# A change to a kernel

A Trainium2 kernel in raw Bass. Each change is traced through the code before it is run; then its result is given, and at the end why.

## The inputs

From the reference program:

~~~python
D_MODEL = 1024
BATCH = 1
SEQ = 256
DEPTH = 2
CHUNK = 64
Q_BLOCK = 128
MEM_LEN = 256
BRANCH_W = D_MODEL // 2
HEAD_DIM = 64
D_RNN = BRANCH_W
RNN_BLOCKS = 8
RNN_BLOCK_W = D_RNN // RNN_BLOCKS
CONV_W = 4
RG_C = 8.0
DSA_HEADS = BRANCH_W // HEAD_DIM
DSA_LATENT = 128
IDX_HEADS = 8
IDX_DIM = 64
TOPK_MAX = 256
FOX_HEADS = BRANCH_W // HEAD_DIM
MEM_HEADS = 4
MEM_HEAD_DIM = 128
NUM_BUCKETS = 32
MAX_DISTANCE = 128
D_FF = 2816
N_BRANCH = 3
EPS = 1e-6
NEG = -1e30
IN_SPLITS = (D_RNN, D_RNN,
             DSA_HEADS * HEAD_DIM, DSA_LATENT, IDX_HEADS * IDX_DIM, IDX_DIM, IDX_HEADS,
             FOX_HEADS * HEAD_DIM, FOX_HEADS * HEAD_DIM, FOX_HEADS * HEAD_DIM, FOX_HEADS,
             D_MODEL, D_MODEL, D_MODEL)
D_IN = sum(IN_SPLITS)
kernel_name = 'hybrid_chunk_causal_rglru_dsa_fox_block'
~~~

The reference program's inputs, by name, type and shape:

~~~text
x: float32 [1, 256, 1024]
mem: float32 [1, 256, 1024]
ffn1_norm: float32 [2, 1024]
ffn1_w_gu: float32 [2, 1024, 5632]
ffn1_w_down: float32 [2, 2816, 1024]
mix_norm: float32 [2, 1024]
w_in: float32 [2, 1024, 6864]
conv_w: float32 [2, 4, 512]
conv_b: float32 [2, 512]
rg_wa: float32 [2, 8, 64, 64]
rg_ba: float32 [2, 512]
rg_wx: float32 [2, 8, 64, 64]
rg_bx: float32 [2, 512]
rg_lambda: float32 [2, 512]
kv_norm: float32 [2, 128]
w_uk: float32 [2, 8, 64, 128]
w_uv: float32 [2, 8, 128, 64]
forget_bias: float32 [2, 8]
w_branch: float32 [2, 3, 512, 1024]
w_out: float32 [2, 1024, 1024]
xattn_norm: float32 [2, 1024]
mem_norm: float32 [2, 1024]
w_mq: float32 [2, 1024, 512]
w_mkv: float32 [2, 1024, 1024]
w_mo: float32 [2, 512, 1024]
ffn2_norm: float32 [2, 1024]
ffn2_w_gu: float32 [2, 1024, 5632]
ffn2_w_down: float32 [2, 2816, 1024]
t5_bias: float32 [32, 8]
final_norm: float32 [1024]
~~~

## The kernel

This version passes the check below. Parts that the changes do not touch are left out, as marked.

~~~python
from contextlib import ExitStack
import numpy as np
import concourse.bass as bass
from concourse import mybir
F32 = mybir.dt.float32
F32R = mybir.dt.float32r
ACT = mybir.ActivationFunctionType
ALU = mybir.AluOpType
AX_X = mybir.AxisListType.X
P = 128
SEQ = 256
D = 1024
KT = D // P
TT = SEQ // P
DEPTH = 2
# ... lines 16 to 19 left out
BT = BW // P
# ... lines 21 to 23 left out
BLOCKS = ((0, 0), (1, 0), (0, 1), (1, 1))
LAST_BLOCKS = ((0, 0), (0, 1), (1, 0), (1, 1))
# ... lines 26 to 30 left out
CONV_W = 4
# ... lines 32 to 36 left out
UC = 2048
HALF = UC // 2
RING = 3
MISC = 208
# ... lines 41 to 49 left out
SUMS_OF = (4, 4, 2, 4, 4, 4)
# ... lines 51 to 66 left out
def qk_slots(s):
    if s % 2 == 0:
        return (0,) if s == 0 else ()
    return tuple(k for k in (s, s + 1) if k < STREAM)
def pv_pair(s):
    return (s - 3) // 2 if s % 2 and 3 <= s < STREAM + 3 else None
FFN_ORDER = [("tile", 0)]
for _i in range(PAIRS - 2):
    FFN_ORDER += [("tile", 2 * _i + 1), ("tile", 2 * _i + 2), ("down", _i)]
FFN_ORDER += [("tile", FT - 3), ("tile", FT - 2), ("tile", FT - 1), ("down", PAIRS - 2), ("down", PAIRS - 1)]
FFN_LOOP = PAIRS - 4
UP_LOADS = [sum(FFN_ORDER[e][0] == "tile" for e in range(c, RING * PAIRS, RING)) for c in range(RING)]
assert len(FFN_ORDER) == RING * PAIRS
class Plan:
    def __init__(self):
        self.units, self.jobs, self.bank, self.use = {}, {}, {}, {}
        self.uses = [0, 0, 0, 0]
        self.job_of = {}
        self.sum_no = {}
        self.last_sums = []
        self.turn = 0
        for st, n in (("ffn1", 0), ("ffn2", 3)):
            if st == "ffn2":
                self.mix()
            self.norm(n)
            for at, (kind, no) in enumerate(FFN_ORDER):
                self.units[(st, at)] = len(self.units)
                if kind == "tile":
                    for g in range(2):
                        self.job((st, no, g), 2 * (no % 2) + g)
                    self.job_of[(st, at)] = (st, no, 1)
                else:
                    self.sum((st, at), at == len(FFN_ORDER) - 1)
        assert len(self.units) % RING == 0
        self.sums = len(self.sum_no)
    def job(self, name, bank=None):
        if bank is None:
            bank = self.turn = (self.turn + 1) % 4
        self.jobs[name] = len(self.jobs)
        self.bank[name], self.use[name] = bank, self.uses[bank]
        self.uses[bank] += 1
    def acc_job(self, name):
        self.jobs[name] = len(self.jobs)
    def unit(self, name):
# ... lines 111 to 119 left out
    def w_unit(self, name):
        self.unit(name)
        if name[0] == "b":
            self.job((name, 0))
            self.job((name, 1))
            self.job_of[name] = (name, 1)
        else:
            self.job(name)
            self.job_of[name] = name
    def mix(self):
        self.norm(1, (0, 1))
        self.job("chan")
# ... lines 132 to 189 left out
PLAN = Plan()
# ... lines 191 to 207 left out
def block_kernel(nc, t, out):
    ctx = ExitStack()
    with ctx:
# ... lines 211 to 230 left out
        xr = at("xr", [P, BT, SEQ + CONV_W])
        gr = at("gr", [P, BT, SEQ])
# ... lines 233 to 244 left out
        act_hi, act_lo = act[:, 0, :, :], act[:, 1, :, :]
# ... lines 246 to 248 left out
        raw_hi, raw_lo = raw_act[:, 0, :, :], raw_act[:, 1, :, :]
# ... lines 250 to 258 left out
        qi = at("qi", [P, BT, SEQ])
        t5_score = at("t5_score", [P, 2, 2, SEQ], over="qc")
        vc = at("vc", [P, TT, BW])
        ki = at("ki", [P, SEQ])
        nat = at("nat", [P, TT, MISC], over="qc")
# ... lines 264 to 267 left out
        pt = at("pt", [P, 2, 2, 2, P])
# ... lines 269 to 289 left out
        ident = at("ident", [P, P])
        diag = at("diag", [P, TT, P])
        ones = at("ones", [P, P])
# ... lines 293 to 303 left out
        rstd = at("rstd", [P, TT])
        scaled_rstd = at("scaled_rstd", [P, TT])
# ... lines 306 to 315 left out
        work = ctx.enter_context(nc.psum_tensor("work", [P, 4, 512], F32))
# ... lines 317 to 320 left out
        def sem(name):
            return ctx.enter_context(nc.semaphore(name))
# ... lines 323 to 329 left out
        job_done = sem("job_done")
# ... lines 331 to 333 left out
        gains_landed = sem("gains_landed")
        first_gains_landed = sem("first_gains_landed")
        first_landed = [sem(f"first_landed{part}") for part in range(2)]
# ... lines 337 to 343 stand in the diff
        nt_scaled = sem("nt_scaled")
        row_done = sem("row_done")
        row_ready = sem("row_ready")
# ... lines 347 to 393 left out
        def wait_done(eng, l, name):
            eng.wait_ge(job_done, l * JOBS + PLAN.jobs[name] + 1)
        def wait_free(eng, l, name):
            b = PLAN.bank[name]
            eng.wait_ge(bank_free[b], l * PLAN.uses[b] + PLAN.use[name] + 1)
# ... lines 399 to 403 left out
        def wait_jobs(eng, l, evacuated, free=None):
# ... lines 405 to 413 left out
        def ps(name):
            return work[:, PLAN.bank[name], :]
# ... lines 416 to 425 left out
            return ps(("pv", j))[:, 0:2 * P].rearrange("p (a t) -> p a t", a=2)
# ... lines 427 to 430 left out
        def split_hi(eng, l, u, part, left, misc=False, up=None):
            slot, turn, u0 = u
            if part == 0:
                if up is not None:
                    eng.wait_ge(up_landed[slot], (l * (2 * UP_LOADS[slot]) + up + (slot != 0)) * 16)
                eng.wait_ge(landed[slot], (l * ROUNDS + turn + (slot != 0)) * 16)
# ... lines 437 to 439 left out
            kind = "misc" if misc else None
            eng.activation(halves(w_hi, slot, kind, part), halves(raw, slot, kind, part), ACT.Copy)\
               .then_inc(hi_ready, 1)
        def split_lo(eng, l, u, part, left=None, misc=False, up=None):
            slot, turn, u0 = u
            eng.wait_ge(hi_ready, l * (2 * UNITS) + u0 * 2 + part + 1)
            kind = "misc" if misc else None
            eng.tensor_tensor(halves(w_lo, slot, kind, part), halves(raw, slot, kind, part),
                              halves(w_hi, slot, kind, part).bitcast(F32), ALU.subtract).then_inc(lo_ready, 1)
# ... lines 449 to 460 left out
        def ffn_unit(st, at, i=0):
            base = PLAN.units[(st, 0)]
            return at % RING, i + (base + at) // RING, i * RING + (base + at)
        def up_of(st, at, i=0):
# ... lines 465 to 468 left out
        def wait_tile(eng, l, st, no, i=0):
            eng.wait_ge(job_done, l * JOBS + i * 4 + (PLAN.jobs[(st, no, 1)] + 1))
        def wait_gate(eng, l, st, no, i=0):
            eng.wait_ge(job_done, l * JOBS + i * 4 + (PLAN.jobs[(st, no, 0)] + 1))
        def wait_tile_bank(eng, l, st, no, g, more, i=0):
# ... lines 474 to 477 left out
        def splits(eng, split, l, name, parts=(0, 1)):
            u = PLAN.units[name] + RING
            misc = u == PLAN.units["misc"]
            first = PLAN.units[("ffn2", 0)]
# ... lines 482 to 486 left out
        def _(sp):
            def load(l, u, src, dst=None):
                slot, turn, u0 = u
# ... lines 490 to 495 left out
            def ffn(l, st, w_gu, w_down):
                gu = w_gu[bass.ds(l, 1)].rearrange("o (k p) (g n) -> p (o k) g n", p=P, g=2)
                dn = w_down[bass.ds(l, 1)].rearrange("o (f p) n -> p (o f) n", p=P)
                def step(at, i=0):
                    u = ffn_unit(st, at, i)
                    kind, no = FFN_ORDER[at]
# ... lines 502 to 540 left out
            for l in range(DEPTH):
# ... lines 542 to 580 left out
                ffn(l, "ffn2", t["ffn2_w_gu"], t["ffn2_w_down"])
            sp.wait_ge(x_ready, 16 * (DEPTH - 1) + 16)
# ... lines 583 to 591 left out
        def _(g):
            g.memset(ident[:], 0.0)
# ... lines 594 to 596 left out
            g.memset(ones[:], 1.0)
# ... lines 598 to 600 left out
            g.affine_select(out=ident[:], in_=ident[:], compare_op=ALU.not_equal, fill=1.0, base=0,
                            pattern=[[-1, P]], channel_multiplier=1)
            g.affine_select(out=causal[:, P:SEQ], in_=causal[:, P:SEQ], compare_op=ALU.is_ge, fill=NEG, base=0,
                            pattern=[[-1, P]], channel_multiplier=1)
# ... lines 605 to 611 stand in the diff
                    g.tensor_scalar(ms[:, tt:tt + 1], ssq[:, tt, 0:1], ssq[:, tt, 1:2], EPS, ALU.add, ALU.add)
                else:
# ... lines 614 to 625 stand in the diff
                g.tensor_tensor(heads, heads, causal[:, P:SEQ].unsqueeze(1).to_broadcast([P, 2, P]), ALU.subtract)\
                 .then_inc(causal_ready, 1)
            def bias_and_score(l, s):
# ... lines 629 to 638 left out
            for tt in range(TT):
                power(0, 0, tt)
            g.wait_ge(consts_landed, 32)
            for first, n, b in bucket_runs():
                g.tensor_copy(brow[:, first:first + n], tab[:, b:b + 1].to_broadcast([HEADS, n]))
            g.memset(brow[:, SEQ - 1 + P:SEQ + P], 0.0)
            g.drain()
            g.wait_ge(job_done, PLAN.jobs[("ffn1", 2 * T5_PAIR, 1)] + 1)
# ... lines 647 to 653 left out
                            bass.AP(tensor=rows_dram, offset=SEQ - 1 - P - ROWS * a,
                                    ap=[[SEQ + P - 1, ROWS], [ROWS * (SEQ + P), HEADS], [1, SEQ]]))\
                 .then_inc(t5_landed, 16)
# ... lines 657 to 663 stand in the diff
                        causal_bias(0)
                    g.wait_ge(ri_ready, l * STREAM + s + 1)
                    s_len = P * ((s % 8) // 4 + 1)
                    g.tensor_tensor(lg[:, s % 2, :, 0:s_len], lg[:, s % 2, :, 0:s_len],
                                    ri[:, s % 2, :].unsqueeze(2).to_broadcast([P, 2, s_len]), ALU.mult)\
                     .then_inc(p_ready, 1)
                    if 0 < s < 4:
                        causal_bias(s)
                    if 8 <= s + 1 < STREAM:
# ... lines 673 to 682 stand in the diff
                for b in blocks:
                    tt, nh = b // 2, b % 2
                    order = BLOCKS if l < DEPTH else LAST_BLOCKS
                    a.wait_ge(x_ready, l * 16 + (4 * st + order.index((tt, nh)) + 1))
                    a.activation(junk[:, b, :], x[:, tt, nh * 512:nh * 512 + 512], ACT.Square,
                                 scale=D ** -0.5, accum_out=ssq[:, tt, nh:nh + 1]).then_inc(ssq_ready, 1)
            def norm_hi(l, n, k, dst, name):
                if k % 2 == 0:
                    wait_done(a, l, name)
                a.activation(dst[:, k, :], ps2(name)[:, k % 2, :], ACT.Copy, scale=gain[:, n, k:k + 1])\
                 .then_inc(act_hi_ready, 1)
            def norm_his(l, n, tiles=range(KT), dst=act_hi):
# ... lines 695 to 697 left out
            def rows_of_x(l, st, dst=act_hi):
                norm_his(l, st, range(4), dst)
                squares(l, st, (0, 1))
                norm_his(l, st, range(4, KT), dst)
                squares(l, st, (2, 3))
            def copy_out(l, name, dst, src=None, scale=1.0):
                wait_done(a, l, name)
                a.activation(dst, ps2(name) if src is None else src, ACT.Copy, scale=scale).then_inc(bank_of(name), 1)
            def ffn(l, st):
# ... lines 707 to 710 left out
                def h_high(no, i=0, dst=h_hi):
                    c = no % 2
                    wait_tile_bank(a, l, st, no, 1, 2, i)
                    a.activation(dst[:, c, :], h_f[:, c, :], ACT.Copy).then_inc(h_hi_ready, 1)
                def nxt(at, part, i=0):
                    kind, no = FFN_ORDER[at]
                    def left():
                        if kind == "tile":
# ... lines 719 to 729 left out
                def triple(n, i=0):
                    at = 1 + RING * n
                    tile(at, i)
                    tile(at + 1, i, False)
                    wait_sum(a, l, (st, at + 2), i + 1)
# ... lines 735 to 740 stand in the diff
                nxt(0, 0)
                nxt(0, 1)
# ... lines 743 to 755 left out
                silu(FT - 1)
                h_high(FT - 1, dst=last_hi)
# ... lines 758 to 763 stand in the diff
                    if j >= 2:
                        wait_evac(a, l, ("b" + kind[1] + "0", j % 2))
                    elif kind != "ga":
                        wait_evac(a, l, ("ba1" if kind == "gc" else "bc1", j % 2))
                    wait_done(a, l, name)
                    a.activation(gate[:, j % 2, :, :], ps2(name), ACT.Tanh, scale=0.5).then_inc(bank_of(name), 1)
                elif kind in ("qb", "qc", "kc"):
                    dst = {"qb": qb, "qc": qc, "kc": kc}[kind]
                    copy_out(l, name, dst[:, 2 * j:2 * j + 2, :])
                elif kind == "vc":
                    copy_out(l, name, vc[:, :, 256 * j:256 * j + 256])
                elif kind == "mk":
                    copy_out(l, name, mem_k[:, 2 * j:2 * j + 2, :])
            def first_split(l, c):
                def left():
                    if c == 0:
                        a.wait_ge(bank_free[3], l * PLAN.uses[3] + 1)
                    elif c == 1 and l:
                        wait_sum(a, l - 1, ("ffn2", RING * PAIRS - 2), 1)
# ... lines 783 to 786 left out
            def first_split_half(part):
                a.wait_ge(first_landed[part], 32)
                a.activation(halves(w_hi, 0, None, part), halves(raw, 0, None, part), ACT.Copy).then_inc(hi_ready, 1)
# ... lines 790 to 795 left out
            a.activation(soft[:, 0:1], minus_half[:, 0:1], ACT.Copy)
            for l in range(DEPTH):
# ... lines 798 to 807 left out
                rows_of_x(l, 1, raw_hi)
                splits(a, split_hi, l, ("ffn1", RING * PAIRS - 1))
                wait_done(a, l, "chan")
                a.activation(ch[:, 5:7, :].rearrange("p n m -> p (n m)"), ps("chan")[:, 5 * BT:7 * BT], ACT.Copy, scale=0.5)
# ... lines 812 to 820 stand in the diff
                        a.wait_ge(nt_scaled, l * 4 + kk // 2 + 1)
                    a.activation(act_hi[:, kk, :], ps2(("nt", 1, kk // 2))[:, kk % 2, :], ACT.Copy,
                                 scale=gain[:, 1, kk:kk + 1]).then_inc(act_hi_ready, 1)
                for j in range(2):
                    splits(a, split_hi, l, f"xr{j}")
                for j in range(2):
                    wait_done(a, l, f"gr{j}")
                    a.activation(gr[:, 2 * j:2 * j + 2, :], ps2(f"gr{j}"), ACT.Gelu_apprx_tanh)\
                     .then_inc(bank_of(f"gr{j}"), 1)
                    splits(a, split_hi, l, f"gr{j}")
                def rg_gates(m):
                    wait_done(a, l, ("rg", m))
                    a.activation(rg_r[:, m, :], ps2(("rg", m))[:, 0, :], ACT.Tanh, scale=0.5, bias=ch[:, 5, m:m + 1])
                    a.activation(rg_i[:, m, :], ps2(("rg", m))[:, 1, :], ACT.Tanh, scale=0.5, bias=ch[:, 6, m:m + 1])\
                     .then_inc(bank_of(("rg", m)), 1)
                wait_done(a, l, "nat")
                a.activation(nat[:], ps("nat")[:, 0:TT * MISC].rearrange("p (a n) -> p a n", a=TT), ACT.Copy)\
                 .then_inc(bank_of("nat"), 1)
                a.drain()
                for tt in range(TT):
                    a.activation(c_nat[:, tt, :], nat[:, tt, HD + HEADS:F_AT], ACT.Square,
# ... lines 842 to 853 left out
                wait_done(a, l, "ki")
                a.activation(ki[0:HD, :], ps("ki")[0:HD, 0:SEQ], ACT.Copy)
                a.activation(ki[HD:P, :], ps("ki")[0:HD, 0:SEQ], ACT.Copy).then_inc(bank_of("ki"), 1)
# ... lines 857 to 868 left out
                copy_out(l, "cT", c_t[:], ps("cT")[:, 0:SEQ])
# ... lines 870 to 875 left out
                for i in range(IDX_SLOTS):
                    blk, h, base, m = idx_slot_of(i)
                    s_len = P * (blk + 1)
                    wait_done(a, l, ("dots", i))
                    if i >= 2:
                        a.wait_ge(score_step, l * 8 + (i - 1))
                    a.activation(lg[:, i % 2, :, 0:s_len], ps2(("dots", i))[:, :, 0:s_len], ACT.Relu)\
                     .then_inc(bank_of(("dots", i)), 1)
                    if i == 2:
                        a.wait_ge(rg_v, l + 1)
                        a.activation(rg_r[:], xr[:, :, 0:SEQ], ACT.Sqrt, scale=-1.0).then_inc(rg_sqrt, 1)
                    if i == 6:
                        a.wait_ge(rg_h, l * 2 + 2)
                        a.activation(o_hi[0][:], gr[:], ACT.Copy).then_inc(oa_ready, 1)
# ... lines 890 to 892 left out
                for s in range(STREAM + 3):
                    if pv_pair(s) is not None:
                        j = pv_pair(s)
                        blk, pr = slot_of(2 * j)
                        wait_done(a, l, ("pv", j))
# ... lines 898 to 903 left out
                                 ps(("pt", k))[:, 0:2 * n_s * P].rearrange("p (h c t) -> p h c t", h=2, t=P))
# ... lines 905 to 917 left out
                            copy_out(l, ("vb", tt), v_b[:, tt, :], ps(("vb", tt)))
                    if s == 8:
                        a.dma_start(mem_x[:], t["mem"][0].rearrange("(a p) d -> p a d", p=P)).then_inc(mem_landed, 16)
                    if s == 10:
                        a.wait_ge(mem_landed, l * 16 + 16)
                        for b in range(2 * TT):
                            a.activation(mem_junk[:, b, :], mem_x[:, b // 2, (b % 2) * 512:(b % 2) * 512 + 512], ACT.Square,
                                         scale=D ** -0.5, accum_out=ssq[:, b // 2, b % 2:b % 2 + 1]).then_inc(ssq_ready, 1)
                    if s == 11:
                        a.wait_ge(rstd_ready, l * 12 + 8)
# ... lines 928 to 951 left out
                def mem_exp(s):
                    a.wait_ge(mmax_ready, l * MEM_SLOTS + s + 1)
                    if s >= 2:
                        wait_done(a, l, ("mpt", s - 2))
                    for j in range(2):
                        e = a.activation(lg[:, s % 2, j, :], mem_logits(s)[:, j, :], ACT.Exp,
                                         scale=scaled_rstd[:, s % 2:s % 2 + 1],
# ... lines 959 to 970 left out
                                 ps(("mpt", s)).rearrange("p (h c t) -> p h c t", h=2, t=P))
# ... lines 972 to 975 left out
                for s in range(MEM_SLOTS):
                    wait_done(a, l, ("mpv", s))
                    a.activation(o_hi[0][:, 2 * (s // 2):2 * (s // 2) + 2, (s % 2) * P:(s % 2) * P + P],
                                 ps(("mpv", s))[:, 0:2 * P].rearrange("p (h t) -> p h t", h=2), ACT.Copy)\
# ... lines 980 to 989 left out
            for tt in range(TT):
                if tt == 1:
                    squares(DEPTH, 0, (3,))
                a.wait_ge(rstd_ready, DEPTH * 12 + tt + 1)
# ... lines 994 to 997 left out
        def _(v):
            def norm_lo(l, n, k, hi, lo, name, order):
                if k % 2 == 0:
                    v.wait_ge(act_hi_ready, l * 48 + (order * 8 + k + 2))
# ... lines 1002 to 1008 left out
            def residual(l, st, scale=None, blocks=range(2 * TT)):
                for b in blocks:
# ... lines 1011 to 1013 left out
                    v.scalar_tensor_tensor(out=x[:, tt, cols], in0=acc[:, tt, cols],
                                           scalar=scaled_rstd[:, tt:tt + 1] if scale is None else scale,
                                           in1=x[:, tt, cols], op0=ALU.mult, op1=ALU.add).then_inc(x_ready, 1)
# ... lines 1017 to 1027 left out
            def ffn(l, st):
                def scaled(no, i=0):
                    c = no % 2
                    wait_gate(v, l, st, no, i)
                    if no == 0:
                        v.wait_ge(row_ready, 2 * l + (st == "ffn2") + 1)
# ... lines 1034 to 1080 left out
            def filler(l, name):
                kind, j = name[:2], int(name[2])
                if kind[0] == "b":
                    for half in range(2):
# ... lines 1085 to 1087 left out
                        if kind == "ba":
                            wait_evac(v, l, f"ga{2 * j + half}")
                            v.scalar_tensor_tensor(out=m2, in0=g2, scalar=1.0, in1=ps2((name, half)), op0=ALU.add,
                                                   op1=ALU.mult).then_inc(bank_of((name, half)), 1)
                            continue
                        wait_evac(v, l, f"g{kind[1]}{2 * j + half}")
# ... lines 1094 to 1106 left out
            for l in range(DEPTH):
# ... lines 1108 to 1127 left out
                def scaled_xr(j):
                    wait_done(v, l, f"xr{j}")
                    v.tensor_tensor(xr[:, 2 * j:2 * j + 2, CONV_W - 1:CONV_W - 1 + SEQ], ps2(f"xr{j}"),
                                    rstd_row[:].unsqueeze(1).to_broadcast([P, 2, SEQ]), ALU.mult)\
                     .then_inc(bank_of(f"xr{j}"), 1)
                wait_evac(v, l, "row")
# ... lines 1134 to 1152 left out
                wait_evac(v, l, "chan")
# ... lines 1154 to 1165 left out
                wait_done(v, l, "fT")
                v.tensor_scalar(f_z[:], ps("fT")[0:HEADS, 0:SEQ], fb[:, bass.ds(l, 1)], None, ALU.add)\
                 .then_inc(bank_of("fT"), 1)
                v.drain().then_inc(fz_ready, 1)
                wait_evac(v, l, "nat")
                v.tensor_scalar(wi[:], nat[:, :, HD:HD + HEADS], HEADS ** -0.5, HD ** -0.5, ALU.mult, ALU.mult)
                v.wait_ge(params_landed, l * 192 + 192)
                for tt in range(TT):
                    v.wait_ge(rstd_ready, l * 12 + 5 + tt)
                    v.scalar_tensor_tensor(out=c_nat[:, tt, :], in0=nat[:, tt, HD + HEADS:F_AT], scalar=rstd[:, tt:tt + 1],
                                           in1=kvg[:], op0=ALU.mult,
                                           op1=ALU.mult).then_inc(c_ready, 1)
# ... lines 1178 to 1190 left out
                wait_evac(v, l, ("rg", BT - 1))
# ... lines 1192 to 1199 left out
                v.scalar_tensor_tensor(out=xr[:, :, 0:SEQ], in0=xr[:, :, 0:SEQ], scalar=1.0, in1=rg_r[:],
                                       op0=ALU.add, op1=ALU.mult).then_inc(rg_v, 1)
                splits(v, split_lo, l, "qi1")
                def index_scores(i):
# ... lines 1204 to 1206 left out
                    wait_evac(v, l, ("dots", i))
# ... lines 1208 to 1233 left out
                for s in range(STREAM + 3):
                    if s < STREAM:
# ... lines 1236 to 1241 left out
                        if s < 8:
                            if blk == 1:
                                v.wait_ge(causal_ready, l * 4 + s - 3)
                            v.scalar_tensor_tensor(out=lgs, in0=logits(s), scalar=-HD ** -0.5,
                                                   in1=fox_bias[:, 2 * pr:2 * pr + 2, 0:s_len], op0=ALU.mult,
# ... lines 1247 to 1251 left out
                        else:
                            v.wait_ge(t5_score_ready, l * 8 + s - 7)
                            v.scalar_tensor_tensor(out=lgs, in0=logits(s), scalar=-HD ** -0.5,
                                                   in1=t5_score[:, s % 2, :, 0:s_len], op0=ALU.mult, op1=ALU.subtract)
# ... lines 1256 to 1264 left out
                    if pv_pair(s) is not None:
                        j = pv_pair(s)
                        blk, pr = slot_of(2 * j)
                        v.wait_ge(o_part, l * O_PARTS + j + 1)
                        dst = (slice(0, P), slice(pr, pr + 2), slice(blk * P, blk * P + P))
# ... lines 1270 to 1276 stand in the diff
                    if s < 8:
                        sc = score[:, s // 4, 0:P * (s // 4 + 1)]
                        for _ in range(2):
# ... lines 1280 to 1283 left out
                        if s % 4 == 3:
                            v.tensor_scalar(sc, sc, 0.5 * TAKEN, NEG, ALU.is_gt, ALU.mult).then_inc(score_ready, 1)
                    if 13 <= s < 17:
                        for k in (2 * (s - 13), 2 * (s - 13) + 1):
                            norm_lo(l, 4, k, mem_hi, mem_lo, ("mt", k // 2), 3)
                    filler(l, FILL[s])
                splits(v, split_lo, l, FILL[STREAM + 2])
                for name in AFTER:
                    filler(l, name)
                    if name[:2] == "bb":
                        for j in (2 * int(name[2]), 2 * int(name[2]) + 1):
                            v.wait_ge(mrg_hi_ready, l * 4 + j + 1)
                            v.scalar_tensor_tensor(out=mrg_lo[:, 2 * j:2 * j + 2, :], in0=merged[:, 2 * j:2 * j + 2, :],
                                                   scalar=0.5, in1=mrg_hi[:, 2 * j:2 * j + 2, :].bitcast(F32), op0=ALU.mult,
# ... lines 1298 to 1314 left out
                for s in range(MEM_SLOTS):
# ... lines 1316 to 1318 left out
                    if s < TT:
                        v.wait_ge(rstd_ready, l * 12 + 9 + s)
# ... lines 1321 to 1328 left out
                for s in range(MEM_SLOTS):
                    v.wait_ge(o_part, l * O_PARTS + STREAM // 2 + s + 1)
                    dst = (slice(0, P), slice(2 * (s // 2), 2 * (s // 2) + 2), slice((s % 2) * P, (s % 2) * P + P))
                    v.tensor_tensor(o_lo[0][dst], ps(("mpv", s))[:, 0:2 * P].rearrange("p (h t) -> p h t", h=2),
                                    o_hi[0][dst].bitcast(F32), ALU.subtract).then_inc(bank_of(("mpv", s)), 1)
# ... lines 1334 to 1348 left out
                else:
                    def final_scale(tt):
                        v.drain()
                        v.wait_ge(rstd_ready, DEPTH * 12 + tt + 1)
                        v.tensor_scalar(final_out[:, tt, 512:D], final_out[:, tt, 512:D], rstd[:, tt:tt + 1], None,
                                        ALU.mult).then_inc(out_ready[1], 1)
# ... lines 1355 to 1359 left out
        def _(pe):
            def ready(l, u, part=1):
                slot, turn, u0 = u
                pe.wait_ge(lo_ready, l * (2 * UNITS) + u0 * 2 + (part + 1 + 2 * RING))
            def transposed(l, n, k, tt):
                mm = pe.transpose(ps2(("nt", n, k // 2))[:, k % 2, tt * P:tt * P + P],
                                  x[:, tt, k * P:(k + 1) * P], ident[:])
                if tt == TT - 1 and k % 2:
                    mm.then_inc(job_done, 1)
# ... lines 1369 to 1377 left out
            def late_transposes(l, n, meanwhile=None):
# ... lines 1379 to 1384 left out
                for k in (4, 5):
                    transposed(l, n, k, 1)
                for k in (6, 7):
# ... lines 1388 to 1394 stand in the diff
            def hi_split(l, u, part):
                pe.wait_ge(hi_ready, l * (2 * UNITS) + u[2] * 2 + part + 1)
            def products(kn, late=False):
                half = kn // 2
                if late:
                    first = [(n, k) for ks in (range(half), range(half, kn)) for n in (0, 1) for k in ks]
                    return first + [(2, k) for k in range(kn)]
                return [(n, k) for n in range(3) for k in range(kn)]
            def operands_ready(l, u, n, k, kn, order=None):
                if k % (kn // 2) == 0 and n < 2:
                    (hi_split, ready)[n](l, u, k // (kn // 2))
                if order is not None and k % 2 == 0:
                    if n == 0:
# ... lines 1408 to 1420 stand in the diff
                        first = k * (UC // kn) + col + m * P
                        mm = pe.matmul(ps2(job)[:, m, :], ww[:, slot, first:first + P], xx[:, k, :],
                                       start=(n == 0 and k == 0 and m == 0), stop=(n == 2 and k == kn - 1),
                                       skip_group_check=True)
                mm.then_inc(job_done, 1)
            def rows(l, u, out_ps, cols, x_hi, x_lo):
                slot = u[0]
                xw = ((x_hi, w_hi), (x_hi, w_lo), (x_lo, w_hi))
                for n, k in products(KT):
                    operands_ready(l, u, n, k, KT)
                    xx, ww = xw[n]
                    for tt in range(TT):
                        mm = pe.matmul(out_ps(tt), xx[:, k, tt * P:tt * P + P],
                                       ww[:, slot, k * 256 + cols[0]:k * 256 + cols[1]],
                                       start=(n == 0 and k == 0 and tt == 0), stop=(n == 2 and k == KT - 1),
                                       skip_group_check=True)
                return mm
            def v_unit(l, name, x_hi, x_lo):
                wait_free(pe, l, name)
                rows(l, unit(name), lambda tt: ps2(name)[:, tt, :], (0, 256), x_hi, x_lo).then_inc(job_done, 1)
            def sum_unit(l, u, a_hi, a_lo, k0, first, last, kk_wait=None, norm=None, blocks=BLOCKS):
# ... lines 1442 to 1470 left out
            def ffn(l, st, order):
                def gate_up(at, i=0, middle=None):
                    u = ffn_unit(st, at, i)
                    no, slot = FFN_ORDER[at][1], u[0]
                    c = no % 2
# ... lines 1476 to 1482 stand in the diff
                        for g in range(2):
                            at_w = k * 256 + g * P
                            mm = pe.matmul(work[:, 2 * c + g, 0:SEQ], ww[:, slot, at_w:at_w + P], xx[:, k, :],
                                           start=(n == 0 and k == 0), stop=(n == 2 and k == KT - 1),
                                           skip_group_check=True)
                            if n == 2 and k == KT - 1:
                                mm.then_inc(job_done, 1)
                def down(at, i=0, hi=h_hi, lo=h_lo, norm=None):
# ... lines 1491 to 1493 left out
                    sum_unit(l, ffn_unit(st, at, i), hi, lo, 0, at == 3, at == RING * PAIRS - 1, operand,
                             norm, LAST_BLOCKS if st == "ffn2" and l + 1 == DEPTH else BLOCKS)
                gate_up(0)
                pe.wait_ge(vec_ready, 1)
                gate_up(1, middle=lambda: rstd_rows(l, st))
                gate_up(2)
                pe.wait_ge(row_ready, 2 * l + (st == "ffn2") + 1)
# ... lines 1501 to 1517 left out
            def filler(l, name):
                kind, j = name[:2], int(name[2])
# ... lines 1520 to 1530 left out
                    two_tiles(l, name, x_hi=mem_hi, x_lo=mem_lo, needs=[("mt", i) for i in range(4)])
# ... lines 1532 to 1545 left out
            pe.transpose(work[:, 3, 0:16], gains_in[0:16, :], ident[0:16, 0:16]).then_inc(setup_pe, 1)
            for l in range(DEPTH):
# ... lines 1548 to 1551 left out
                if l == 0:
                    pe.wait_ge(gain_ready, 1)
                    pe.wait_ge(gains_landed, 4 * 16)
                    pe.transpose(work[:, 3, 0:80], gains_in[:], ident[0:80, 0:80]).then_inc(setup_pe, 1)
                    keep_busy(16)
                ffn(l, "ffn1", 0)
                def params():
                    wait_free(pe, l, "chan")
                    pe.wait_ge(params_landed, l * 192 + 192)
                    pe.matmul(ps("chan")[:, 0:8 * BT], chan_in[:], ident[0:8 * BT, 0:8 * BT], start=True, stop=True)\
                      .then_inc(job_done, 1)
                    wait_free(pe, l, "ukT")
                    for m in range(BT):
                        mm = pe.transpose(ps("ukT")[:, m * P:m * P + P], w_uk[:, m, :], ident[:])
                    mm.then_inc(job_done, 1)
                late_transposes(l, 1, params)
                def rg_gates(m):
                    wait_free(pe, l, ("rg", m))
                    for n, w in enumerate((wa, wx)):
# ... lines 1571 to 1582 stand in the diff
                wait_free(pe, l, "nat")
                rows(l, u, lambda tt: ps("nat")[:, tt * MISC:tt * MISC + MISC], (0, MISC), act_hi, act_lo)\
                    .then_inc(job_done, 1)
# ... lines 1586 to 1588 left out
                wait_jobs(pe, l, ["nat"], "fT")
                for tt in range(TT):
                    mm = pe.transpose(ps("fT")[0:HEADS, tt * P:tt * P + P], nat[:, tt, F_AT:MISC], ident[:])
                mm.then_inc(job_done, 1)
                wait_free(pe, l, "ki")
                for tt in range(TT):
                    mm = pe.transpose(ps("ki")[0:HD, tt * P:tt * P + P], nat[:, tt, 0:HD], ident[:])
                mm.then_inc(job_done, 1)
                two_tiles(l, "qi0")
# ... lines 1598 to 1600 left out
                wait_free(pe, l, "cT")
                for tt in range(TT):
                    mm = pe.transpose(ps("cT")[:, tt * P:tt * P + P], c_nat[:, tt, :], ident[:])
                mm.then_inc(job_done, 1)
                two_tiles(l, "qi1")
                for i in range(IDX_SLOTS):
                    blk, h, base, m = idx_slot_of(i)
                    s_len = P * (blk + 1)
                    wait_jobs(pe, l, ["ki", f"qi{m // 2}"], ("dots", i))
# ... lines 1610 to 1612 left out
                    mm.then_inc(job_done, 1)
                    if i in IDX_FILL:
                        filler(l, IDX_FILL[i])
                for s in range(STREAM + 3):
                    for k in qk_slots(s):
# ... lines 1618 to 1620 left out
                        wait_jobs(pe, l, [f"qc{pr // 2}", f"kc{pr // 2}"] if k < 8 else [f"qb{pr // 2}", ("kb", pr // 2)])
# ... lines 1622 to 1626 left out
                        mm.then_inc(job_done, 1)
                    if pv_pair(s) is not None:
                        n = pv_pair(s)
                        for k in (2 * n, 2 * n + 1):
                            blk, pr = slot_of(k)
                            values = vc if k < 8 else v_b
                            wait_jobs(pe, l, [("pt", k)] + (["vc0", "vc1"] if k < 8 else [("vb", 0), ("vb", 1)]), ("pv", n))
# ... lines 1634 to 1638 left out
                        mm.then_inc(job_done, 1)
                    if 0 <= s - 1 < STREAM:
# ... lines 1641 to 1643 left out
                        wait_free(pe, l, ("pt", k))
                        for j in range(2):
                            for c in range(n_s):
                                col = (j * n_s + c) * P
                                mm = pe.transpose(ps(("pt", k))[:, col:col + P], lg[:, k % 2, j, c * P:c * P + P], ident[:])
                        mm.then_inc(job_done, 1)
                    if s in (2, 3):
                        wait_jobs(pe, l, ["ukT", "cT"], ("kb", s - 2))
# ... lines 1652 to 1654 left out
                        mm.then_inc(job_done, 1)
                    if s == 8:
                        for tt in range(TT):
                            wait_jobs(pe, l, ["cT"], ("vb", tt))
                            pe.matmul(ps(("vb", tt)), c_t[:, tt * P:tt * P + P], w_uv[:].rearrange("p h d -> p (h d)"),
                                      start=True, stop=True).then_inc(job_done, 1)
                    if 13 <= s < 17:
                        pe.wait_ge(mem_scaled, (l + 1) * TT)
                        wait_free(pe, l, ("mt", s - 13))
# ... lines 1664 to 1667 left out
                        mm.then_inc(job_done, 1)
# ... lines 1669 to 1678 left out
                for s in range(MEM_SLOTS):
                    wait_jobs(pe, l, [f"mk{s // 2}", f"mq{s // 2}"])
# ... lines 1681 to 1684 left out
                    mm.then_inc(job_done, 1)
                for j in range(2):
                    v_unit(l, f"mv{j}", mem_hi, mem_lo)
                    for s in (2 * j, 2 * j + 1):
                        pe.wait_ge(mp_ready, l * MEM_SLOTS + s + 1)
                        wait_free(pe, l, ("mpt", s))
                        for h in range(2):
                            for c in range(2):
                                mm = pe.transpose(ps(("mpt", s))[:, (2 * h + c) * P:(2 * h + c + 1) * P],
                                                  lg[:, s % 2, h, c * P:c * P + P], ident[:])
                        mm.then_inc(job_done, 1)
                for s in range(MEM_SLOTS):
                    wait_jobs(pe, l, [("mpt", s), f"mv{s // 2}"], ("mpv", s))
# ... lines 1698 to 1700 left out
                            mm = pe.matmul(ps(("mpv", s))[:, j * P:j * P + P], mem_v[:, c, h * P:h * P + P],
                                           mem_pt[s // 2][:, s % 2, j, c, :], start=(c == 0), stop=(c == 1))
                    mm.then_inc(job_done, 1)
                for j in range(2):
                    sum_unit(l, unit(f"mo{j}"), o_hi[0], o_lo[0], 2 * j, j == 0, j == 1,
                             lambda kk, j=j: wait_jobs(pe, l, [("mpv", 2 * j), ("mpv", 2 * j + 1)]), (l, 3))
# ... lines 1707 to 1725 left out
~~~

## The check

Each version is built for the chip and then run in the instruction-level simulator with its race detector on. The run must end, and the outputs must be finite and agree with the reference within bounds. A version can fail by a data race, a semaphore race, a deadlock, NaN or inf, wrong values, a read of memory that it has not written, or a refusal by the build. The simulator fills memory that was never written with NaN and refuses most reads of bytes that still belong to an earlier tile.

## Change 1, to the kernel above

~~~diff
--- before.py
+++ after.py
@@ -337,7 +337,7 @@
         consts_landed = sem("consts_landed")
         params_landed = sem("params_landed")
         ssq_ready = sem("ssq_ready")
-        mix_diag = sem("mix_diag")
+        diag_ready = sem("diag_ready")
         rstd_ready = sem("rstd_ready")
         act_hi_ready = sem("act_hi_ready")
         nt_evacuated = sem("nt_evacuated")
@@ -605,7 +605,7 @@
             g.affine_select(out=chunked[:, P + CHUNK:SEQ], in_=chunked[:, P + CHUNK:SEQ], compare_op=ALU.is_ge,
                             fill=NEG, base=-CHUNK, pattern=[[0, CHUNK]], channel_multiplier=1)
             g.drain().then_inc(consts_ready, 1)
-            def power(l, n, tt, diagonal=True):
+            def power(l, n, tt):
                 step = (SUMS_OF + SUMS_OF[:1])[n] // TT
                 g.wait_ge(ssq_ready, l * SSQ + (sum(SUMS_OF[:n]) + step * (tt + 1)))
                 if step == 2:
@@ -614,12 +614,9 @@
                     g.tensor_scalar(ms[:, tt:tt + 1], ssq[:, tt, 0:1], 1.0 / LAT, EPS, ALU.mult, ALU.add)
                 g.drain()
                 e = g.tensor_tensor(rstd[:, tt:tt + 1], ms[:, tt:tt + 1], minus_half[:, 0:1], ALU.pow)
-                if diagonal:
+                if n == 4:
                     g.drain()
-                    e = g.tensor_scalar(diag[:, tt, :], ident[:], rstd[:, tt:tt + 1], None, ALU.mult)
-                    if n in (0, 4, 5, 6):
-                        e = g.tensor_scalar(scaled_rstd[:, tt:tt + 1], rstd[:, tt:tt + 1],
-                                            float(P) ** -0.5 if n == 4 else 0.5, None, ALU.mult)
+                    e = g.tensor_scalar(scaled_rstd[:, tt:tt + 1], rstd[:, tt:tt + 1], float(P) ** -0.5, None, ALU.mult)
                 e.then_inc(rstd_ready, 1)
             def causal_bias(pr):
                 heads = fox_bias[:, 2 * pr:2 * pr + 2, P:SEQ]
@@ -657,7 +654,7 @@
             for l in range(DEPTH):
                 for n in (1, 2):
                     for tt in range(TT):
-                        power(l, n, tt, False)
+                        power(l, n, tt)
                 for s in range(STREAM):
                     if s == 0:
                         g.wait_ge(bias_landed, l * 32 + 32)
@@ -673,10 +670,10 @@
                         bias_and_score(l, s + 1)
                     if s == 10:
                         for tt in range(TT):
-                            power(l, 3, tt, False)
+                            power(l, 3, tt)
                 for n in range(4, len(SUMS_OF) + 1):
                     for tt in range(TT):
-                        power(l, n, tt, l + 1 < DEPTH or n < len(SUMS_OF))
+                        power(l, n, tt)
         @block.scalar
         def _(a):
             def squares(l, st, blocks=range(2 * TT)):
@@ -735,6 +732,7 @@
                     h_high(2 * n + 2, i)
                     for part in range(2):
                         nxt(at + 2, part, i)
+                diagonals(l, 10 if st == "ffn2" else 0, True)
                 a.wait_ge(row_done, 2 * l + (st == "ffn2") + 1)
                 a.activation(rstd_row[:], acc2(0)[:, 0, :], ACT.Copy).then_inc(row_ready, 1)
                 silu(0)
@@ -758,6 +756,12 @@
                 if st == "ffn1":
                     splits(a, split_hi, l, (st, at + 2))
                     splits(a, split_hi, l, (st, at + 3))
+            def diagonals(l, first, scaled=False):
+                for tt in range(TT):
+                    a.wait_ge(rstd_ready, l * 12 + first + tt + 1)
+                    a.activation(diag[:, tt, :], ident[:], ACT.Copy, scale=rstd[:, tt:tt + 1]).then_inc(diag_ready, 1)
+                    if scaled:
+                        a.activation(scaled_rstd[:, tt:tt + 1], rstd[:, tt:tt + 1], ACT.Copy, scale=0.5)
             def filler(l, name):
                 kind, j = name[:2], int(name[2])
                 if kind[0] == "g" and kind != "gr":
@@ -812,9 +816,7 @@
                 a.activation(ch[:, 0:5, :].rearrange("p n m -> p (n m)"), ps("chan")[:, 0:5 * BT], ACT.Copy)
                 a.activation(ch[:, 7, :], ps("chan")[:, 7 * BT:8 * BT], ACT.Copy).then_inc(bank_of("chan"), 1)
                 copy_out(l, "ukT", w_uk[:], ps("ukT").rearrange("p (m c) -> p m c", m=BT))
-                for tt in range(TT):
-                    a.wait_ge(rstd_ready, l * 12 + 3 + tt)
-                    a.activation(diag[:, tt, :], ident[:], ACT.Copy, scale=rstd[:, tt:tt + 1]).then_inc(mix_diag, 1)
+                diagonals(l, 2)
                 copy_out(l, "row", rstd_row[:], ps("row")[:, 0:SEQ])
                 for kk in range(KT):
                     if kk % 2 == 0:
@@ -1270,7 +1272,7 @@
                         v.tensor_tensor(o_lo[j < 4][dst], pv_ps(j), o_hi[j < 4][dst].bitcast(F32),
                                         ALU.subtract).then_inc(bank_of(("pv", j)), 1)
                     splits(v, split_lo, l, ahead, (1,))
-                    if s == 0:
+                    if s == 4:
                         v.wait_ge(oa_ready, l * 1 + 1)
                         v.tensor_tensor(o_lo[0][:], gr[:], o_hi[0][:].bitcast(F32), ALU.subtract)
                         v.drain().then_inc(oa_lo_ready, 1)
@@ -1388,7 +1390,7 @@
                     for tt in range(TT):
                         transposed(l, n, k, tt)
             def rstd_rows(l, st):
-                pe.wait_ge(rstd_ready, l * 12 + (12 if st == "ffn2" else 2))
+                pe.wait_ge(diag_ready, l * (3 * TT) + (6 if st == "ffn2" else 2))
                 for tt in range(TT):
                     mm = pe.matmul(acc2(0)[:, 0, tt * P:tt * P + P], ones[:], diag[:, tt, :], start=True, stop=True)
                 mm.then_inc(row_done, 1)
@@ -1408,13 +1410,15 @@
                         pe.wait_ge(act_hi_ready, l * 48 + ORDER_OF[order] * 8 + k + 2)
                     elif n == 2:
                         wait_nt(pe, l, order, k // 2)
-            def two_tiles(l, name, col=0, x_hi=act_hi, x_lo=act_lo, kn=KT, job=None, order=None, needs=()):
+            def two_tiles(l, name, col=0, x_hi=act_hi, x_lo=act_lo, kn=KT, job=None, order=None, needs=(), middle=None):
                 job = job or name
                 u = unit(name)
                 slot = u[0]
                 wait_jobs(pe, l, needs, job)
                 xw = ((x_hi, w_hi), (x_hi, w_lo), (x_lo, w_hi))
                 for n, k in products(kn, order is not None):
+                    if middle and n == 1 and k == 0:
+                        middle()
                     operands_ready(l, u, n, k, kn, order)
                     xx, ww = xw[n]
                     for m in range(2):
@@ -1476,7 +1480,7 @@
                     for g in range(2):
                         wait_tile_bank(pe, l, st, no, g, 1, i)
                     for n, k in products(KT, at == 0):
-                        if n == 1 and k == 0 and middle:
+                        if n == 1 and k == KT // 2 and middle:
                             middle()
                         operands_ready(l, u, n, k, KT, order if at == 0 else None)
                         xx, ww = ((act_hi, w_hi), (act_hi, w_lo), (act_lo, w_hi))[n]
@@ -1571,12 +1575,13 @@
                         mm = pe.matmul(ps2(("rg", m))[:, n, :], w[:, m, :], xc[:, m, :], start=True, stop=True)
                     mm.then_inc(job_done, 1)
                 two_tiles(l, "xr0", x_hi=raw_hi, x_lo=raw_lo, order="raw")
-                wait_free(pe, l, "row")
-                pe.wait_ge(mix_diag, l * TT + TT)
-                for tt in range(TT):
-                    mm = pe.matmul(ps("row")[:, tt * P:tt * P + P], ones[:], diag[:, tt, :], start=True, stop=True)
-                mm.then_inc(job_done, 1)
-                two_tiles(l, "xr1", x_hi=raw_hi, x_lo=raw_lo)
+                def mix_row():
+                    wait_free(pe, l, "row")
+                    pe.wait_ge(diag_ready, l * (3 * TT) + 4)
+                    for tt in range(TT):
+                        mm = pe.matmul(ps("row")[:, tt * P:tt * P + P], ones[:], diag[:, tt, :], start=True, stop=True)
+                    mm.then_inc(job_done, 1)
+                two_tiles(l, "xr1", x_hi=raw_hi, x_lo=raw_lo, middle=mix_row)
                 two_tiles(l, "gr0", order=1)
                 two_tiles(l, "gr1")
                 u = unit("misc")
~~~

### Trace

1. Hunks in order.
- `mix_diag` becomes `diag_ready`.
- `power` loses `diagonal`. GpSimd no longer writes `diag`, and writes `scaled_rstd` only for n == 4.
- The calls of `power` drop the argument.
- ScalarE's `ffn` calls `diagonals(l, 10 or 0, True)` before the `row_done` wait.
- The new `diagonals` waits on `rstd_ready`, writes `diag`, increments `diag_ready`, and may write `scaled_rstd`.
- The mix section calls `diagonals(l, 2)`.
- VectorE's `o_lo[0]` subtraction moves from s == 0 to s == 4.
- `rstd_rows` waits on `diag_ready`.
- `two_tiles` gains `middle`.
- `gate_up` runs `middle` at k == KT // 2 = 4 of n == 1.
- The "row" matmuls move inside `xr1`.

2. `rstd_ready` counts. Each `power` still increments once, with TT = 2. n = 0 gives 1, 2; n = 1 gives 3, 4; n = 2 gives 5, 6; n = 3 gives 7, 8; n = 4 gives 9, 10; n = 5 gives 11, 12; n = 6 gives 13, 14, which are 1, 2 of the next layer. `diagonals` waits for `l * 12 + first + tt + 1`: first = 0 gives 1, 2; first = 2 gives 3, 4; first = 10 gives 11, 12. These are the intended norms. For l = 1 they are 13, 14, then 15, 16, then 23, 24. Counts hold.

3. `diag_ready` counts. Each call adds 2, with three calls a layer, so 6 = 3 * TT. PE waits `l * 6 + 2`, `+ 4`, `+ 6`. Layer 1 waits 8, 10, 12. Only ScalarE increments it, so no other increment can meet these waits.

4. Can `diag` be rewritten while PE still reads it? After the ffn1 write, PE reads it and increments `row_done`; ScalarE waits for that before going on. After the mix write, `copy_out(l, "row", ...)` waits for job "row". After the ffn2 write comes `row_done` again. Each later write is behind these waits on ScalarE's own stream.

5. Can GpSimd overwrite `rstd` while ScalarE reads it as a scale? `power(l, 1, tt)` waits for `ssq_ready` increments of norm 1. These are made by ScalarE squares issued after the ffn1 `diagonals`; ScalarE is strict FIFO by the Trainium skill's page on PSUM. Norm 2's squares follow `diagonals(l, 2)`, and norm 6's follow ffn2. Closed.

6. `scaled_rstd` has two writers now. The first reader after ScalarE's write is VectorE's `residual` with scale None. ScalarE writes both columns before `a.activation(rstd_row[:], ...).then_inc(row_ready, 1)`, and VectorE's `scaled(0)` does `v.wait_ge(row_ready, ...)` before any residual. GpSimd's n == 4 write waits for ssq from later ScalarE work that follows x updates, so it is after the ffn1 residual's reads. ScalarE's ffn2 write follows `mem_exp`, which reads the n == 4 value on ScalarE and has waited for `mmax_ready` of every slot.

7. Next layer's ffn1 write to column 0 waits for `rstd_ready` 13, which needs `ssq_ready` for blocks (0,0) and (0,1), which need their `x_ready`. Both residual reads of column 0 are over. Column 1 likewise with 14. Factors: 0.5 for n = 0, 5, 6 and P ** -0.5 for n = 4 as before. The last layer's n = 6 wrote no scale before either.

8. Does anything read the old n == 4 `diag`? The printed readers are `rstd_rows` and the row job, which use norms 0/5/6 and 1. No printed line uses the n == 4 one.

9. First use of `ident` on ScalarE is now in layer 0 ffn1. GpSimd writes it before `g.drain().then_inc(consts_ready, 1)`, and `power(0, 0, tt)` comes after that drain, so `rstd_ready` >= 1 covers it. Operands are a [P, 1] SBUF scale with Copy, a legal form. In `power` the pow follows a drain, and the scaled write follows another.

10. Does the ffn `diagonals` wait close a cycle? It needs `rstd_ready`, which needs ScalarE squares made before ffn and GpSimd. In layer 0, `power(0, 0, tt)` precedes GpSimd's wait for an ffn1 job. PE gets `diag_ready` from this point, then ScalarE gets `row_done`. No cycle.

11. `rstd_rows` now runs in `gate_up(1)` at n = 1, k = 4, after `operands_ready` has waited for lo part 0 of unit 1, but before part 1. Could VectorE make that lo half only after `row_ready`, which it awaits in `scaled(0)`? Unit 1 belongs to the three units prepared ahead of the ffn body: `splits` prepares unit + RING, and `nxt(0, part)` on ScalarE prepares unit 3 after `row_ready`. VectorE's matching lines are left out, so its lo order for unit 1 is not shown; nothing printed places it behind `scaled(0)`.

12. `acc2(0)` still free at the later point? The old wait on `rstd_ready` implied the residual reads; `diag_ready` follows that same wait. The first `down` comes after PE's `row_ready` wait. Closed.

13. `mix_row` inside `xr1`. `job_done` order: `mix_row` increments before xr1's last matmul does, so xr0, row, xr1 keep their numbers. The new order asks for xr1's bank before row is issued. Does that bank depend on row? `job` steps banks round robin by 4, so xr0, row and xr1 take three different banks. VectorE's `scaled_xr(0)`, which needs the row, frees only xr0's.

14. Could a `("nt", 1, k)` hold xr1's bank, since ScalarE reads those after `copy_out` of "row"? Four nt jobs fill one 2 KiB bank each (2 * 256 fp32). All are alive until after the row. Were they in the four banks of `work`, row itself could have had no bank in the passing version. They cannot all be there; `acc_job` exists for bankless jobs. The Plan lines are left out. With chan, ukT, xr0, row in turn, xr1 gets chan's bank, freed by ScalarE before `diagonals(l, 2)`.

15. xr1's hi halves: `splits(a, split_hi, l, (st, at + 2))` and `(st, at + 3)` end ffn1 on ScalarE, and one more call for the last ffn1 unit comes before the chan wait. Those give xr0, xr1 and gr0, all before `diagonals(l, 2)`. The n = 0 pass of xr1 needs only hi, and `middle` precedes the first lo wait. No cycle. The row group writes another bank, so its start flag does not clear xr1's bits.

16. s == 4 move. `o_lo[0]` is written from `gr` and `o_hi[0]`. Pairs with j >= 4 overwrite index 0, and pair 4 is at s = 11, so s = 4 is earlier. `o_hi[0]` likewise. Would PE wait for `oa_lo_ready` in a filler at s < 4, while VectorE needs logits of slots up to 4? `qk_slots(3)` issues 3 and 4, so a "ba" filler at s = 4 or later is safe; one at s <= 2 would block. The FILL table is left out. By ScalarE's lines, "ba0" follows `ga0` and `ga1`, and qb fillers are due before slot 8. Nothing printed puts it earlier. Whether another buffer overlays `gr` during s = 0..4 is in left-out lines too.

17. Weighing. Counts, orderings and factors all close. The riskiest new access is VectorE's read of a ScalarE-written `scaled_rstd`, closed by `v.wait_ge(row_ready, ...)`. What remains is a possible hang from the filler table or the lo order, on which no printed line shows a fault. The forecast is a pass.

Verdict before the run: it passes the check (chance of passing: 77 in 100).

### Result

The version passed the check.

## Why change 1 passed

A near version deadlocked:

~~~text
DeadlockException: Deadlock detected!
simulate(): machine quiescent with 15 timeline(s) still parked — deadlock:
  Core 0: ACT waits for PE, PE waits for ACT.
  The program has branches, so an instruction said to be still to come may never run.
  Core 0: ACT is stuck at I-1257 (Activation, kernel.py:710): job_done (Sem114) is 55 and must be >= 56. PE I-59
~~~

From that version to this one:

~~~diff
--- before.py
+++ after.py
@@ -78,8 +78,4 @@
 UP_LOADS = [sum(FFN_ORDER[e][0] == "tile" for e in range(c, RING * PAIRS, RING)) for c in range(RING)]
 assert len(FFN_ORDER) == RING * PAIRS
-KEPT = {"chan": (2, 75), "ukT": (4, 75), "row": (4, 10), "xr": (54, 90), "gr": (54, 40), "nat": (54, 20),
-        "rg": (9, 25), "fT": (2, 15), "ki": (2, 60), "qi": (54, 40), "cT": (2, 40), "dots": (5, 10), "pt": (5, 25),
-        "pv": (8, 50), "kb": (9, 20), "vb": (4, 20), "mt": (9, 60), "g": (54, 30), "b": (27, 45), "q": (54, 30),
-        "k": (54, 30), "v": (54, 30), "mk": (54, 30), "mq": (54, 30), "mv": (54, 30), "mpt": (5, 20), "mpv": (9, 25)}
 class Plan:
     def __init__(self):
@@ -87,7 +83,7 @@
         self.uses = [0, 0, 0, 0]
         self.job_of = {}
-        self.clock, self.free = 0, [0, 0, 0, 0]
         self.sum_no = {}
         self.last_sums = []
+        self.turn = 0
         for st, n in (("ffn1", 0), ("ffn2", 3)):
             if st == "ffn2":
@@ -106,9 +102,5 @@
     def job(self, name, bank=None):
         if bank is None:
-            kind = name[0] if isinstance(name, tuple) else name
-            work, kept = next((KEPT[p] for p in (kind, kind[:2], kind[0]) if p in KEPT))
-            bank = min(range(4), key=lambda b: (self.free[b], b))
-            self.clock += work
-            self.free[bank] = self.clock + kept
+            bank = self.turn = (self.turn + 1) % 4
         self.jobs[name] = len(self.jobs)
         self.bank[name], self.use[name] = bank, self.uses[bank]
~~~

The place most easily broken is `two_tiles(l, "xr1", ..., middle=mix_row)`. `wait_jobs(pe, l, needs, job)` asks for xr1's bank before `mix_row` issues the "row" matmuls, though row is the earlier job. Sharing a bank, xr1 would wait for row's evacuation, row would never be issued, and ScalarE's `copy_out(l, "row", ...)` would wait for ever.

`bank = self.turn = (self.turn + 1) % 4` prevents it: row and xr1 are neighbours and differ.

The near version took the smallest `free`. From zero, taking the order chan, ukT, xr0, row (partly left out), chan gets bank 0 (2 + 75 = 77), ukT bank 1 (6 + 75 = 81), xr0 bank 2 (60 + 90 = 150) and row bank 3 (64 + 10 = 74). The least is 74, so xr1 gets row's bank.

The message fits: 4 nt + 44 tile + 4 nt jobs + chan + ukT + xr0 = 55 done, and row is the 56th. ACT holds "job_done (Sem114) is 55 and must be >= 56". The PE side is cut off, so its wait is likely the one in xr1's `wait_jobs`. The rule, from the code: a job issued inside another must not have the bank that the outer one first waits for.

The trace in hindsight. The forecast was right. Step 13 decided it: it saw that the new order "asks for xr1's bank before row is issued" and closed it with the round robin. Step 14 supports it: xr1 comes four turns after chan, so it takes chan's bank. No step's conclusion is false, but step 16 credits ScalarE's lines with "ba0" following ga0 and ga1; the printed line that shows it is VectorE's `wait_evac(v, l, f"ga{2 * j + half}")`. Step 17 names `scaled_rstd` as the riskiest access, while the near version's deadlock points to the bank in step 13. Steps 11, 14, 15 and 16 rested partly on left-out lines: VectorE's lo order, the Plan, the unit order, the FILL table and what overlays `gr`. The pass settles, for the simulator, the hang doubts of 11 and 16 and the overlay doubt; no run on a chip is shown.

To carry over. When a job is moved into the middle of another that first waits for its own bank, compute both banks from the allocator: the inner job must not hold the bank that the outer one waits to have freed.
